# A change to a kernel

A Trainium2 kernel in raw Bass. Each change is traced through the code before it is run; then its result is given, and at the end why.

## The inputs

From the reference program:

~~~python
D_MODEL = 1024
BATCH = 1
SEQ = 1024
DEPTH = 1
DEC_BATCH = 8
DEC_SEQ = 1
PAST_LEN = 2048
PAGE_SIZE = 128
HEAD_DIM = 64
N_HEADS_SB = 8
SB_WIDTH = N_HEADS_SB * HEAD_DIM
SB_BLOCK = 128
SB_BIAS_INIT = -6.0
DIL_CONFIGS = ((128, 1), (512, 4), (2048, 16))
N_DIL_GROUPS = len(DIL_CONFIGS)
HEADS_PER_GROUP = 4
DIL_GROUP_WIDTH = HEADS_PER_GROUP * HEAD_DIM
DIL_WIDTH = N_DIL_GROUPS * DIL_GROUP_WIDTH
IN_SPLITS = (SB_WIDTH,) * 3 + (DIL_WIDTH,) * 3 + (D_MODEL,) * 2
IN_WIDTH = sum(IN_SPLITS)
ROPE_THETA = 10000.0
RMS_EPS = 1e-6
N_EXPERTS = 64
N_EXPERT_GROUPS = 8
TOPK_GROUPS = 4
TOP_K = 8
D_EXPERT = 256
D_SHARED = 256
ROUTED_SCALE = 2.5
MOE_BLOCK_PROMPT = 128
MOE_BLOCK_SAMPLE = 8
kernel_name = 'hybrid_stickbreak_dilated_moe_step'
F32 = jnp.float32
_drawn_inputs = setup_inputs
def setup_inputs(seed: int = 0) -> dict:
    key = jax.random.key(seed)
    ks = iter(jax.random.split(key, 32))
    def nrm(shape, scale=1.0):
        return jax.random.normal(next(ks), shape, jnp.float32) * scale
    def gain(shape):
        return 1.0 + nrm(shape, 0.02)
    n_pages = PAST_LEN // PAGE_SIZE
    n_used = DEC_BATCH * n_pages
    n_pool = n_used + max(1, n_used // 4)
    inp = {}
    inp['x_prompt'] = nrm((BATCH, SEQ, D_MODEL))
    inp['x_sample'] = nrm((DEC_BATCH, DEC_SEQ, D_MODEL))
    inp['cache_sb_kv'] = nrm((DEPTH, n_pool, PAGE_SIZE, 2, N_HEADS_SB, HEAD_DIM))
    inp['page_table'] = jax.random.permutation(next(ks), n_pool)[:n_used].reshape(DEC_BATCH, n_pages).astype(jnp.int32)
    for g, (win, _) in enumerate(DIL_CONFIGS):
        inp['cache_win%d_kv' % g] = nrm((DEPTH, DEC_BATCH, min(win, PAST_LEN), 2, HEADS_PER_GROUP, HEAD_DIM))
    inp['norm1_g'] = gain((DEPTH, D_MODEL))
    inp['w_in'] = nrm((DEPTH, D_MODEL, IN_WIDTH), D_MODEL ** -0.5)
    inp['qn_g'] = gain((DEPTH, HEAD_DIM))
    inp['kn_g'] = gain((DEPTH, HEAD_DIM))
    inp['sb_bias'] = SB_BIAS_INIT + nrm((DEPTH, N_HEADS_SB), 0.1)
    inp['w_br_a'] = nrm((DEPTH, SB_WIDTH, D_MODEL), SB_WIDTH ** -0.5)
    inp['w_br_b'] = nrm((DEPTH, DIL_GROUP_WIDTH, D_MODEL), DIL_GROUP_WIDTH ** -0.5)
    inp['w_out'] = nrm((DEPTH, D_MODEL, D_MODEL), D_MODEL ** -0.5)
    inp['norm2_g'] = gain((DEPTH, D_MODEL))
    inp['w_router'] = nrm((DEPTH, D_MODEL, N_EXPERTS), D_MODEL ** -0.5)
    inp['router_bias'] = nrm((DEPTH, N_EXPERTS), 0.01)
    inp['w_e_gate'] = nrm((DEPTH, N_EXPERTS, D_MODEL, D_EXPERT), D_MODEL ** -0.5)
    inp['w_e_up'] = nrm((DEPTH, N_EXPERTS, D_MODEL, D_EXPERT), D_MODEL ** -0.5)
    inp['w_e_down'] = nrm((DEPTH, N_EXPERTS, D_EXPERT, D_MODEL), D_EXPERT ** -0.5)
    inp['w_s_gate'] = nrm((DEPTH, D_MODEL, D_SHARED), D_MODEL ** -0.5)
    inp['w_s_up'] = nrm((DEPTH, D_MODEL, D_SHARED), D_MODEL ** -0.5)
    inp['w_s_down'] = nrm((DEPTH, D_SHARED, D_MODEL), D_SHARED ** -0.5)
    return inp
def setup_inputs(seed=0):
    import zlib
    import numpy as np
    out = dict(_drawn_inputs(seed))
    spreads = {}
    factors = {'qn_g': 3.554, 'kn_g': 3.178}
    for name, (base, spread) in spreads.items():
        noise = np.random.default_rng([zlib.crc32(name.encode()), seed]).standard_normal(out[name].shape)
        drawn = base * np.exp(spread * noise) if base else spread * noise
        out[name] = __import__('jax').numpy.asarray(drawn.astype(out[name].dtype))
    for name, factor in factors.items():
        out[name] = (out[name] * factor).astype(out[name].dtype)
    return out
~~~

## The kernel

This version passes the check below. Parts that the changes do not touch are left out, as marked.

~~~python
import math
from contextlib import ExitStack
import numpy as np
import concourse.bass as bass
from concourse import mybir
ALU = mybir.AluOpType
ACT = mybir.ActivationFunctionType
F32 = mybir.dt.float32
F32R = mybir.dt.float32r
I32 = mybir.dt.int32
AX_X = mybir.AxisListType.X
P = 128
D = 1024
S = 1024
NS = 8
T = S + NS
NT = S // P + 1
# ... lines 18 to 20 left out
HD = 64
SBH = 8
SBW = SBH * HD
WIN = (128, 512, 2048)
# ... lines 25 to 27 left out
GW = GH * HD
DW = NG * GW
KC = D // P
E = 64
# ... lines 32 to 34 left out
TOPK = 8
DE = 256
BLK = 160
QT = 4
TURN = 2
NBLK = -(-((T * TOPK + E * (BLK - 1)) // BLK) // TURN) * TURN
# ... lines 41 to 55 left out
def build(nc, a, o):
# ... lines 57 to 61 left out
    scratch = dict(
        ht=dram("ht_scratch", [P, KC * T]),
        samp=dram("samp_scratch", [NS, 3 * SBW + 3 * DW]),
        dv=dram("dv_scratch", [S, DW]),
        znew=dram("znew_scratch", [NS, NG * GH]),
        mde=dram("mde_scratch", [NS * NG * GH, 3]),
        od=dram("od_scratch", [NG, T, GW + 2 * GH]),
        x1=dram("x1_scratch", [T, D]),
        x2=dram("x2_scratch", [T + BLK, D]),
        sz=dram("sz_scratch", [P, NS * NPAGES * SBH]),
        h2=dram("h2_scratch", [T + BLK, D]),
        table=dram("table_scratch", [(E * -(-T // BLK) + 1) * BLK, 2], I32),
    )
    with ExitStack() as ctx:
        sb = lambda name, shape, dt=F32: ctx.enter_context(nc.sbuf_tensor(name, shape, dt))
        held = []
        def semaphore(name):
            held.append(nc.alloc_semaphore(name=name))
            return held[-1]
# ... lines 81 to 87 stand in the diff
            branches = ctx.enter_context(ExitStack())
            odT = branches.enter_context(nc.sbuf_tensor("odT", [P, GW // P, T], F32))
            phase_windows(nc, a, o, scratch, ident, turned, odT)
            oT = branches.enter_context(nc.sbuf_tensor("oT", [P, SBH // 2, T], F32))
            phase_stick(nc, a, o, scratch, ident, turned, oT)
            nc.clear_and_free_semaphores(held)
            nc.all_engine_barrier()
            phase_gate(nc, a, o, scratch, turned, oT, odT)
# ... lines 96 to 102 stand in the diff
    items = plan_projection()
    NI = len(items)
    NSTAGE = 4
# ... lines 106 to 114 left out
    assert len(CHUNK_AT) == NCH
# ... lines 116 to 118 left out
    with ExitStack() as ctx:
        sb = lambda name, shape, dt=F32: ctx.enter_context(nc.sbuf_tensor(name, shape, dt))
        sem = sc["semaphore"]
# ... lines 122 to 206 left out
        def stores(i):
# ... lines 208 to 212 left out
            if n in (1, 2):
                dst = (sb_prompt[0, 0, r0:r0 + P, n - 1] if t < NT - 1 else sb_sample[0, :, 0, n - 1])
# ... lines 215 to 231 left out
        with nc.Block() as block:
            @block.sync
            def _(sp):
# ... lines 235 to 238 left out
                def load_keys(n):
# ... lines 240 to 242 left out
                    if c == 0:
                        sp.dma_start(q[:, s % 2, :], sc["samp"][s:s + 1, 0:SBW].broadcast_to([P, SBW])).then_inc(q_in[s % 2], 16)
                    for j in range(GP):
                        pg = sp.value_load(pages[0:1, n * GP + j:n * GP + j + 1], min_val=0, max_val=n_pool - 1)
                        sp.dma_start(kbuf[:, n % NKB, j, :], pool_kv[bass.ds(pg, 1), :, 0, :].rearrange("n p d -> (n p) d")).then_inc(k_in[n % NKB], 16)
                load_x(0)
                sp.dma_start(gain[:, :], a["norm1_g"].broadcast_to([P, D])).then_inc(gain_in, 16)
# ... lines 250 to 254 left out
                sp.dma_start(qkgain[:, 0, :], a["qn_g"].broadcast_to([P, HD])).then_inc(rope_in, 16)
                sp.dma_start(qkgain[:, 1, :], a["kn_g"].broadcast_to([P, HD])).then_inc(rope_in, 16)
# ... lines 257 to 265 left out
                for i in range(NI):
                    t = items[i]["t"]
                    if plan[i]:
# ... lines 269 to 273 left out
                        for dst, c0, w in plan[i]:
                            sp.dma_start(dst, stage[:m, i % NSTAGE, c0:c0 + w]).then_inc(stored[i % NSTAGE], 16)
# ... lines 276 to 290 left out
            def _(pool):
                pool.memset(eps[:, :], EPS).then_inc(eps_set, 1)
                def low_w(u):
                    pool.wait_ge(w_hi_ready, u + 1)
                    pool.tensor_tensor(w_lo(u), w_raw(u), w_hi(u).bitcast(F32), ALU.subtract).then_inc(w_lo_pool, 1)
                for u in range(KC):
                    low_w(u)
                for i in range(NI):
                    k, t = divmod(i, NT)
                    if k < NK - 1 and t == NT - 1:
                        for c in range(POOL_LOW):
                            low_w((k + 1) * KC + c)
                    if not items[i]["normed"]:
                        continue
                    m = rows_of(t)
                    pool.wait_ge(stage_ready, i + 1)
                    if n_normed[i]:
                        pool.wait_ge(sqr_used, n_normed[i])
                    s_ = stage[:m, i % NSTAGE, :]
                    pool.tensor_tensor(sqr[:m, :], s_, s_, ALU.mult).then_inc(sqr_ready, 1)
            @block.scalar
            def _(act):
# ... lines 313 to 317 left out
                def split_w(u):
# ... lines 319 to 325 left out
                    act.activation(w_hi(u), w_raw(u), ACT.Copy).then_inc(w_hi_ready, 1)
                def square(t):
# ... lines 328 to 331 left out
                    act.activation(rms[:m, t:t + 1], ss[:m, t:t + 1], ACT.Sqrt, scale=1.0 / D, bias=eps[:m, :]).then_inc(rms_ready, 1)
                def take_hT(t):
# ... lines 334 to 338 left out
                    act.activation(rawT(t), pH[:, :].rearrange("p (c t) -> p c t", t=P)[:, :, :m], ACT.Copy).then_inc(raw_ready, 1)
                    act.wait_ge(raw_ready, t + 1)
                    act.activation(hT_hi[:, :, t * P:t * P + m], rawT(t), ACT.Copy).then_inc(hi_ready, 1)
# ... lines 342 to 352 left out
                for i in range(NI + 3):
# ... lines 354 to 365 left out
                    if i < NI:
# ... lines 367 to 375 left out
                        scale = HD ** -0.5 if items[i]["n"] == 0 else 1.0
                        act.activation(stage[:m, i % NSTAGE, :w], pP[:m, i % 4, :w], ACT.Copy, scale=scale).then_inc(stage_ready, 1)
                    j = i - 1
                    if 0 <= j < NI and items[j]["normed"]:
                        m = rows_of(items[j]["t"])
                        act.wait_ge(sqr_used, n_normed[j + 1])
                        act.activation(hrms[:m, :], hss[:m, :], ACT.Sqrt, scale=1.0 / HD, bias=eps[:m, :]).then_inc(hrms_ready, 1)
                    j = i - 3
                    if j >= 0 and items[j]["turned"]:
# ... lines 385 to 390 left out
                        act.activation(turned[:, TURN_BASE[n]:TURN_BASE[n] + 4, t * P:(t + 1) * P],
                                       pT[:, n_turned[j] % 2, :].rearrange("p (c t) -> p c t", t=P),
                                       ACT.Copy).then_inc(turn_copied, 1)
            @block.vector
            def _(dve):
# ... lines 396 to 474 left out
            def _(pe):
# ... lines 476 to 521 left out
def phase_stick(nc, a, o, sc, ident, turned, oT):
    QC = 512
    R = 2
# ... lines 525 to 551 left out
    with ExitStack() as ctx:
        sb = lambda name, shape, dt=F32: ctx.enter_context(nc.sbuf_tensor(name, shape, dt))
        sem = sc["semaphore"]
# ... lines 555 to 558 left out
        before = sb("before", [P, P])
# ... lines 560 to 621 left out
        with nc.Block() as block:
            @block.sync
            def _(sp):
                sp.dma_start(pages[:, :], a["page_table"].rearrange("s (n a) -> a (s n)", a=1)).then_inc(pages_in, 16)
                sp.dma_start(bias[:, :], a["sb_bias"].broadcast_to([P, SBH])).then_inc(consts_in, 16)
                sp.dma_start(ntri[:, :], a["ntri"]).then_inc(consts_in, 16)
                sp.dma_start(nones[:, :], a["nones"]).then_inc(consts_in, 16)
                sp.dma_start(before[:, :], a["before"]).then_inc(consts_in, 16)
                sp.dma_start(v[:, :, :], o[2][0, 0, :, 1].rearrange("(t p) h d -> p t (h d)", p=P)).then_inc(v_in, 16)
                sp.dma_start(s_z[:, :, :, :].rearrange("p s a h -> p (s a h)"), sc["sz"]).then_inc(z_in, 16)
                sp.wait_ge(pages_in, 16)
                for m in range(NS * NPC):
                    if m >= NVB:
                        sp.wait_ge(s_v_used, m - NVB + 1)
                    for j in range(GP):
                        pg = sp.value_load(pages[0:1, m * GP + j:m * GP + j + 1], min_val=0, max_val=n_pool - 1)
                        sp.dma_start(vbuf[:, m % NVB, j, :], pool_kv[bass.ds(pg, 1), :, 1, :].rearrange("n p d -> (n p) d")).then_inc(vs_in[m % NVB], 16)
            @block.vector
            def _(dve):
# ... lines 641 to 715 left out
            def _(pool):
# ... lines 717 to 724 left out
                for i in range(TICKS):
                    if i < NI:
# ... lines 727 to 734 left out
                        dst, old, s_ = later[:, kk], later[:, 1 - kk], soft[:, i % R]
# ... lines 736 to 764 left out
            def _(act):
# ... lines 766 to 808 left out
            def _(pe):
# ... lines 810 to 887 left out
def phase_windows(nc, a, o, sc, ident, turned, odT):
# ... lines 889 to 919 left out
    with ExitStack() as ctx:
        sb = lambda name, shape, dt=F32: ctx.enter_context(nc.sbuf_tensor(name, shape, dt))
        sem = sc["semaphore"]
# ... lines 923 to 1000 left out
        with nc.Block() as block:
            @block.sync
            def _(sp):
# ... lines 1004 to 1047 left out
            def _(pe):
# ... lines 1049 to 1112 left out
            def _(act):
                for i in range(STEPS):
                    if i < NI:
                        nk = items[i]["nk"]
                        act.wait_ge(nmax_ready, i + 1)
                        if i >= PR:
                            act.wait_ge(packed_out[i % PR], out_value[i - PR])
                        for h in range(GH):
                            last = act.activation(e[:, i % ER, h, :nk * P], e[:, i % ER, h, :nk * P], ACT.Exp, bias=nmax[:, i % ER, h:h + 1],
                                                  accum_out=packed[:, i % PR, GW + GH + h:GW + GH + h + 1])
                        last.then_inc(e_ready, 1)
                    j = i - 1
                    if 0 <= j < NI:
                        nk = items[j]["nk"]
                        act.wait_ge(eT_psum, j + 1)
                        if j >= 2:
                            act.wait_ge(pv_done, j - 1)
                        act.activation(eT[:, j % 2, :GH * nk * P], pT[:, :GH * nk * P], ACT.Copy).then_inc(eT_ready, 1)
                    if i == ZE:
                        act.wait_ge(smax_ready, 1)
                        act.activation(zt[:, :], zt[:, :], ACT.Exp, bias=smax[:, :], accum_out=mde[:, 1:2]).then_inc(se_ready, 1)
                    for t in tile_at(i, WEIGH):
                        m = rows_of(t)
                        act.wait_ge(wg_sub, t + 1)
                        act.activation(wg[:m, t % 2, :, :], wg[:m, t % 2, :, :], ACT.Exp).then_inc(wg_ready, 1)
                    for t in tile_at(i, TURN_M):
                        m = rows_of(t)
                        act.wait_ge(mixed_psum, t + 1)
                        act.activation(odT[:, :, t * P:t * P + m], pM[:, :2 * P].rearrange("p (c t) -> p c t", c=2)[:, :, :m],
                                       ACT.Copy).then_inc(odT_ready, 1)
            @block.vector
            def _(dve):
# ... lines 1145 to 1158 left out
                for i in range(STEPS):
                    if i < NI:
# ... lines 1161 to 1170 left out
                        dve.tensor_tensor(e[:, i % ER, :, :nk * P].rearrange("p (a b) n -> p b a n", b=2), pS[:, :, :, :nk * P],
                                          mask.unsqueeze(1).unsqueeze(1).broadcast_to([P, 2, GH // 2, nk * P]), ALU.add).then_inc(s_masked, 1)
# ... lines 1173 to 1218 left out
                    for t in tile_at(i, MIX):
# ... lines 1220 to 1226 left out
                        dve.tensor_tensor(w, w, den[:m, :].unsqueeze(1).broadcast_to([m, NG, GH]), ALU.mult).then_inc(share_ready, 1)
                    for t in tile_at(i, WEIGH):
# ... lines 1229 to 1235 left out
                        dve.tensor_tensor(wg[:m, t % 2, :, :], cb[:, :, GW:GW + GH], top[:m, :].unsqueeze(1).broadcast_to([m, NG, GH]), ALU.subtract).then_inc(wg_sub, 1)
            @block.gpsimd
            def _(pool):
# ... lines 1239 to 1248 left out
                def mix(t):
# ... lines 1250 to 1253 left out
                    for g in range(NG):
                        pool.tensor_tensor(part[:m, g, :].rearrange("p (h d) -> p h d", d=HD), comb[:m, t % 2, g, :GW].rearrange("p (h d) -> p h d", d=HD),
                                           wg[:m, t % 2, g, :].unsqueeze(2).broadcast_to([m, GH, HD]), ALU.mult).then_inc(part_step, 1)
# ... lines 1257 to 1274 left out
def phase_gate(nc, a, o, sc, turned, oT, odT):
# ... lines 1276 to 1285 left out
    with ExitStack() as ctx:
        sb = lambda name, shape, dt=F32: ctx.enter_context(nc.sbuf_tensor(name, shape, dt))
        sem = sc["semaphore"]
# ... lines 1289 to 1313 left out
        with nc.Block() as block:
            @block.sync
            def _(sp):
                def load_w(m):
                    f, k = divmod(m, 2)
                    if m >= RW:
                        sp.wait_ge(w_lo_ready, m - RW + 1)
                    c0 = G0 + k * D + f * P
                    sp.dma_start(w_raw[:, m % RW], w_view[:, :, c0:c0 + P]).then_inc(w_in[m % RW], 16)
                def load_h(piece):
                    n, c0, c1 = PIECES[piece]
                    cols = slice(n * NC, (n + 1) * NC)
                    sp.dma_start(h_raw[:, n, c0:c1, :], sc["ht"].rearrange("p (c t) -> p c t", c=KC)[:, c0:c1, cols]).then_inc(h_in[piece], 16)
                load_w(0)
                load_h(0)
                load_h(1)
                load_w(1)
                sp.dma_start(wa, a["w_br_a"][0].rearrange("(c p) n -> p c n", p=P)).then_inc(br_in, 16)
                sp.dma_start(wb, a["w_br_b"][0].rearrange("(c p) n -> p c n", p=P)).then_inc(br_in, 16)
                load_h(2)
                load_w(2)
                load_h(3)
                for m in range(RW, NU):
                    load_w(m)
            @block.tensor
            def _(pe):
                for i in range(NI):
                    f, n = divmod(i, 3)
                    cols = slice(n * NC, (n + 1) * NC)
                    if f == 0:
                        pe.wait_ge(h_lo_ready, n + 1 if n == 0 else n + 2)
                    if i >= 2:
                        pe.wait_ge(half_ready, 2 * (i - 1))
                    for k in range(2):
                        m = 2 * f + k
                        r = m % RW
                        if n == 0:
                            pe.wait_ge(w_lo_ready, m + 1)
                        for c in range(KC):
                            if i == 0 and k == 0 and c == KC // 2:
                                pe.wait_ge(h_lo_ready, 2)
                            pe.matmul(pG[:, i % 2, k, :NC], w_hi[:, r, c, :], hT_hi[:, c, cols], start=(c == 0), stop=False)
                            pe.matmul(pG[:, i % 2, k, :NC], w_hi[:, r, c, :], hT_lo[:, c, cols], start=False, stop=False)
                            last = pe.matmul(pG[:, i % 2, k, :NC], w_lo[:, r, c, :], hT_hi[:, c, cols], start=False, stop=(c == KC - 1))
                    last.then_inc(gates_ready, 1)
                    if i == 0:
                        pe.wait_ge(br_in, 32)
                    for k, (w, x, nk) in enumerate(((wa, oT, SBW // P), (wb, odT, GW // P))):
                        for c in range(nk):
                            last = pe.matmul(pG[:, i % 2, 2 + k, :NC], w[:, c, f * P:(f + 1) * P], x[:, c, cols],
                                             start=(c == 0), stop=(c == nk - 1))
                    last.then_inc(br_ready, 1)
            @block.scalar
            def _(act):
                def split(m):
# ... lines 1369 to 1371 left out
                    act.activation(w_hi[:, m % RW], w_raw[:, m % RW], ACT.Copy).then_inc(w_hi_ready, 1)
                def split_h(piece):
                    n, c0, c1 = PIECES[piece]
                    act.wait_ge(h_in[piece], 16)
                    act.activation(hT_hi[:, c0:c1, n * NC:(n + 1) * NC], h_raw[:, n, c0:c1, :], ACT.Copy).then_inc(h_hi_ready, 1)
                def move_windows(s):
                    for g in range(NG):
                        src = caches[g][0, s].rearrange("w a h d -> (w a h d)")[2 * GW:]
                        dst = win_s[g][0, s].rearrange("w a h d -> (w a h d)")[:(WIN[g] - 1) * 2 * GW]
                        act.dma_start(dst.rearrange("(p n) -> p n", p=P), src.rearrange("(p n) -> p n", p=P)).then_inc(copies_out, 16)
# ... lines 1382 to 1402 left out
            def _(dve):
                def low(m):
                    dve.wait_ge(w_hi_ready, m + 1)
                    dve.tensor_tensor(w_lo[:, m % RW], w_raw[:, m % RW], w_hi[:, m % RW].bitcast(F32), ALU.subtract).then_inc(w_lo_ready, 1)
                def low_h(piece):
                    n, c0, c1 = PIECES[piece]
                    dve.wait_ge(h_hi_ready, piece + 1)
                    dve.tensor_tensor(hT_lo[:, c0:c1, n * NC:(n + 1) * NC], h_raw[:, n, c0:c1, :],
                                      hT_hi[:, c0:c1, n * NC:(n + 1) * NC].bitcast(F32), ALU.subtract).then_inc(h_lo_ready, 1)
                low(0)
                low_h(0)
                low_h(1)
                low(1)
                low_h(2)
                for i in range(NI):
                    f, n = divmod(i, 3)
                    if i == 1:
                        low_h(3)
                    if f < KC - 1 and n >= 1:
                        low(2 * f + 1 + n)
                    dve.wait_ge(br_ready, i + 1)
                    dve.wait_ge(sig_ready, i + 1)
                    if i >= 2:
                        dve.wait_ge(mix_ready, i - 1)
                    for k in range(2):
                        dve.tensor_tensor(half[:, i % 2, k, :], sig[:, i % 2, k, :], pG[:, i % 2, 2 + k, :NC], ALU.mult).then_inc(half_ready, 1)
            @block.gpsimd
            def _(pool):
                for i in range(NI):
                    f, n = divmod(i, 3)
                    pool.wait_ge(half_ready, 2 * (i + 1))
                    pool.tensor_tensor(mixT[:, f, n * NC:(n + 1) * NC], half[:, i % 2, 0, :], half[:, i % 2, 1, :], ALU.add).then_inc(mix_ready, 1)
def phase_out_route(nc, a, o, sc, ident, turned, expert_row, slot_info):
# ... lines 1436 to 1447 left out
    x2 = late[:, 2 * D:4 * D].rearrange("p (n d) -> p n d", d=D)
# ... lines 1449 to 1466 left out
    with ExitStack() as ctx:
        sb = lambda name, shape, dt=F32: ctx.enter_context(nc.sbuf_tensor(name, shape, dt))
        sem = sc["semaphore"]
# ... lines 1470 to 1477 left out
        zero = h2[:BLK // 5, 1, :]
# ... lines 1479 to 1487 left out
        before = sb("before_r", [P, P])
# ... lines 1489 to 1514 left out
        count = sb("count", [P, E])
# ... lines 1516 to 1522 left out
        pY = ctx.enter_context(nc.psum_tensor("pY", [P, 2, D], F32))
# ... lines 1524 to 1535 left out
        zero_out = sem("o_zero_out")
# ... lines 1537 to 1568 left out
        slots_ready = sem("r_slots_ready")
        xs_in = [sem(f"h_x_in{i}") for i in range(2)]
        x2_out = [sem(f"h_stored{i}") for i in range(2)]
# ... lines 1572 to 1577 left out
        with nc.Block() as block:
            @block.sync
            def _(sp):
                for c in range(KC):
                    sp.dma_start(wo[:, c, :], a["w_out"][0, c * P:(c + 1) * P, :]).then_inc(w_in[c], 16)
                sp.dma_start(gain, a["norm2_g"].broadcast_to([P, D])).then_inc(gain_in, 16)
                for dst, src in ((before[:, :], a["before"]), (ones[:, :], a["ones"]), (earlier[:, :, :], a["earlier"]),
                                 (number[:, :], a["number"]), (tokid[:, :], a["tokid"]), (turn_first[:, :], a["turn_first"]),
                                 (rbias[:, :], a["router_bias"].broadcast_to([P, E]))):
                    sp.dma_start(dst, src).then_inc(consts_in, 16)
# ... lines 1588 to 1594 stand in the diff
                for t in range(NT + 1):
                    if t < NT:
                        m = rows_of(t)
# ... lines 1598 to 1605 left out
                    if t >= 1:
                        u = t - 1
                        m = rows_of(u)
                        sp.wait_ge(h2_ready, u + 1)
                        sp.dma_start(sc["x1"][u * P:u * P + m, :], x[:m, u % 2, :]).then_inc(stored[u % 2], 16)
# ... lines 1611 to 1617 stand in the diff
                        m = rows_of(t)
                        if t >= 2:
                            sp.wait_ge(x2_ready, t - 1)
                        sp.dma_start(xs[:m, t % 2, :], sc["x1"][t * P:t * P + m, :]).then_inc(xs_in[t % 2], 16)
                    if t >= 1:
# ... lines 1623 to 1629 stand in the diff
            def _(pool):
                pool.memset(fill, 0).then_inc(fill_zero, 1)
                pool.memset(eps[:, :], EPS).then_inc(set_up, 1)
                pool.memset(zero, 0.0).then_inc(set_up, 1)
                pool.wait_ge(fill_out, 32)
                for t in range(NT):
                    m = rows_of(t)
                    pool.wait_ge(dest_ready, t + 1)
                    pool.wait_ge(pairs_ready, t + 1)
                    for k in range(TOPK):
                        j = t * TOPK + k
                        pool.indirect_dma_start(sc["table"], bass.IndirectOffsetOnAxis(ap=dest[:m, j:j + 1], axis=0),
                                                pairs[:m, j, :], None).then_inc(scattered, 16)
                pool.wait_ge(where_ready, 1)
                pool.wait_ge(mlo_ready, NT)
                pool.wait_ge(scattered, 16 * NT * TOPK)
                pool.indirect_dma_start(table, None, by_block, bass.IndirectOffsetOnAxis(ap=where[:NBLK, 0:1], axis=0)).then_inc(table_in, 16)
            @block.tensor
            def _(pe):
# ... lines 1649 to 1719 left out
                pe.matmul(pR[0:1, :NBLK], eb[:NBLK, 1:2], ident[:NBLK, :NBLK], start=True, stop=True).then_inc(eb_psum, 1)
# ... lines 1721 to 1725 left out
                pe.transpose(pT[:, 3 * P:3 * P + NBLK], tail_weight, ident[:NBLK, :NBLK]).then_inc(table_psum, 1)
                pe.wait_ge(silu_ready, NGU)
                pe.wait_ge(hid_ready, NGU)
                for t in range(NT):
# ... lines 1730 to 1732 left out
                    for k in range(2):
                        for f in range(NF):
                            last = pe.matmul(pY[:m, t % 2, k * 512:(k + 1) * 512], hid[:, f, t * P:t * P + m], wd[:, f, k * 512:(k + 1) * 512],
                                             start=(f == 0), stop=(f == NF - 1))
                    last.then_inc(shared_ready, 1)
            @block.scalar
            def _(act):
                def high_mix(t):
# ... lines 1741 to 1743 left out
                    act.activation(mix_hi[:, t % 2, :, :m], mixT[:, :, t * P:t * P + m], ACT.Copy).then_inc(mhi_ready, 1)
                high_mix(0)
                for c in range(KC):
                    act.wait_ge(w_in[c], 16)
                    act.activation(wo_hi[:, c, :], wo[:, c, :], ACT.Copy).then_inc(whi_ready, 1)
                high_mix(1)
                act.wait_ge(set_up, 2)
                for b in range(NT + 2):
                    if b < NT:
                        m = rows_of(b)
                        act.wait_ge(x1_ready, b + 1)
# ... lines 1755 to 1761 stand in the diff
                        act.wait_ge(ss_ready, b + 1)
                        act.activation(rms[:m, b:b + 1], ss[:m, b:b + 1], ACT.Sqrt, scale=1.0 / D, bias=eps[:m, :]).then_inc(rms_ready, 1)
# ... lines 1764 to 1766 left out
                    if 0 <= u < NT:
                        m = rows_of(u)
                        act.wait_ge(h2T_psum, u + 1)
                        act.activation(h2T[:, :, u * P:u * P + m], pT[:, :].rearrange("p (c t) -> p c t", t=P)[:, :, :m], ACT.Copy).then_inc(h2T_ready, 1)
# ... lines 1771 to 1778 left out
                for i in range(NGU):
# ... lines 1780 to 1783 left out
                    act.activation(up[:, i % 2, :], pG[:, i % 2, 1, :NC], ACT.Copy).then_inc(silu_ready, 1)
            @block.vector
            def _(dve):
# ... lines 1787 to 1844 left out
                def count_blocks():
# ... lines 1846 to 1864 left out
                    dve.tensor_scalar(expert_row[0:1, NBLK:], turns[0:1, :], -2.0, None, ALU.add).then_inc(row_ready, 1)
# ... lines 1866 to 1885 left out
                for b in range(NT + 4):
# ... lines 1887 to 1892 left out
                    if b < NT:
# ... lines 1894 to 1897 left out
                        dve.tensor_tensor(xt, pY[:m, b % 2, :], xt, ALU.add).then_inc(x1_ready, 1)
# ... lines 1899 to 1911 left out
                for q in range(QT):
                    dve.tensor_copy(tail_weight[:, q * (BLK - P):(q + 1) * (BLK - P)], slot_weight[:, P:])
                    last = dve.tensor_scalar(tail_rows[:, q * (BLK - P):(q + 1) * (BLK - P)], tablef[:, P:], float(QT), float(q), ALU.mult, ALU.add)
                last.then_inc(tablef_ready, 1)
                dve.wait_ge(eb_psum, 1)
                dve.tensor_copy(expert_row[0:1, :NBLK], pR[0:1, :NBLK]).then_inc(row_ready, 1)
                hidden(NGU - 1)
                dve.wait_ge(table_psum, 1)
                dve.tensor_copy(slot_info[:, :, 0], pT[:, :NBLK]).then_inc(slots_ready, 1)
                dve.tensor_copy(slot_info[:, :, 1], pT[:, P:P + NBLK]).then_inc(slots_ready, 1)
                dve.tensor_copy(slot_info[:, :, 2].bitcast(F32), pT[:, 2 * P:2 * P + NBLK]).then_inc(slots_ready, 1)
                dve.tensor_copy(slot_info[:, :, 3].bitcast(F32), pT[:, 3 * P:3 * P + NBLK]).then_inc(slots_ready, 1)
                for t in range(NT):
                    m = rows_of(t)
                    dve.wait_ge(shared_ready, t + 1)
                    dve.wait_ge(xs_in[t % 2], 16 * (t // 2 + 1))
                    if t >= 2:
# ... lines 1929 to 1934 stand in the diff
    NF = DE // P
    TAIL = BLK - P
    QW = D // QT
    JC = KC // QT
# ... lines 1939 to 1945 stand in the diff
        sem = sc["semaphore"]
        w = sb("w_e", [P, 2, 3, KC * DE])
# ... lines 1948 to 1954 stand in the diff
        xT = sb("xT", [P, 2, KC, BLK])
        silu = sb("silu_e", [P, NF, BLK])
# ... lines 1957 to 1971 stand in the diff
        xT_ready = sem("e_xT_ready")
        whi_ready = sem("e_whi_ready")
        wlo_ready = sem("e_wlo_ready")
# ... lines 1975 to 1980 left out
        y_copied = sem("e_y_copied")
        def seen(it, j, back):
            return not isinstance(it, int) or it * U + j >= back
        with nc.Block() as block:
            def load_last(eng):
                assert T * TOPK > 2 * U * BLK
                return eng.value_load(expert_row[0:1, NBLK:NBLK + 1], min_val=1, max_val=NBLK // U - 2) + 1
            @block.sync
            def _(sp):
                def body(it):
                    for j in range(U):
                        r = j % 2
                        e = sp.value_load(expert_row[0:1, bass.ds(it * U + j, 1)], min_val=0, max_val=E - 1)
                        for k in range(3):
                            if seen(it, j, 2):
                                sp.wait_ge(y_ready if k == 2 else gu_ready, it * U + (j - 1))
                            sp.dma_start(w[:, r, k, :], w_views[k][bass.ds(e, 1)].rearrange("e p n -> (e p) n")).then_inc(w_in[k][r], 16)
                body(0)
                with sp.Fori(1, load_last(sp) + 1) as it:
                    body(it)
            @block.gpsimd
            def _(pool):
                def gather(it, j):
                    r = j % 2
                    if seen(it, j, 2):
                        pool.wait_ge(x_psum, it * (3 * U) + 3 * (j - 1))
                    pool.tensor_copy(index[:, r, :], slot_info[:, bass.ds(it * U + j, 1), 0:2]).then_inc(index_ready, 1)
                    pool.wait_ge(index_ready, it * U + (j + 1))
                    pool.nop(nofuse=True)
                    pool.indirect_dma_start(rows[:, r, :], None, sc["h2"], bass.IndirectOffsetOnAxis(ap=index[:, r, 0:1], axis=0)).then_inc(rows_in[r], 16)
                    pool.indirect_dma_start(tail[:, r, :], None, h2_quarters, bass.IndirectOffsetOnAxis(ap=index[:, r, 1:2], axis=0)).then_inc(rows_in[r], 16)
                def aim(it, j):
                    pool.tensor_copy(target[:, j % 2, :], slot_info[:, bass.ds(it * U + j, 1), :]).then_inc(target_ready, 1)
                def scatter(it, j):
# ... lines 2015 to 2027 stand in the diff
                        if old is not None:
                            aim(old, j)
                            scatter(old, j)
# ... lines 2031 to 2034 left out
                    body(it, it - LAG)
                for n in range(LAG):
# ... lines 2037 to 2043 stand in the diff
                def turn_rows(it, j, q):
                    r = j % 2
                    if q == 0:
                        pe.wait_ge(rows_in[r], it * (U * 16) + 32 * (j // 2 + 1))
                    if seen(it, j, 1):
# ... lines 2049 to 2057 left out
                def gate_up(it, j, turn_next):
                    r = j % 2
                    pe.wait_ge(xT_ready, it * (3 * U) + (3 * j + 3))
                    if seen(it, j, 1):
# ... lines 2062 to 2072 left out
                def down(it, j):
# ... lines 2074 to 2076 left out
                    if seen(it, j, 1):
                        pe.wait_ge(y_copied, it * (2 * U) + 2 * j)
# ... lines 2079 to 2103 left out
            @block.scalar
            def _(act):
                def w_high(it, j):
                    r = j % 2
                    act.wait_ge(w_in[2][r], it * (U * 8) + 16 * (j // 2 + 1))
                    if seen(it, j, 2):
                        act.wait_ge(y_ready, it * U + (j - 1))
                    act.activation(whi[:, r, :], w[:, r, 2, :], ACT.Copy).then_inc(whi_ready, 1)
                def gate(it, j):
                    r = j % 2
                    act.wait_ge(gu_ready, it * U + (j + 1))
                    act.activation(silu[:, :, :].rearrange("p f t -> p (f t)"), pG[:, 0, :NF * BLK], ACT.Silu).then_inc(silu_ready, 1)
                def hid_high(it, j):
                    r = j % 2
                    act.wait_ge(hid_ready, it * U + (j + 1))
                    if seen(it, j, 2):
                        act.wait_ge(y_ready, it * U + (j - 1))
                    act.activation(hhi[:, r, :, :], hid[:, r, :, :P], ACT.Copy).then_inc(hhi_ready, 1)
# ... lines 2122 to 2131 stand in the diff
                        gate(it, j)
                        hid_high(it, j)
                        if which != "first" or j > 0:
# ... lines 2135 to 2140 left out
            @block.vector
            def _(dve):
                def take_rows(it, j, q):
                    r = j % 2
                    dve.wait_ge(x_psum, it * (3 * U) + (3 * j + q + 1))
                    if seen(it, j, 2):
# ... lines 2147 to 2149 left out
                    else:
                        dve.tensor_copy(xT[:, r, :, P:].rearrange("p (q c) t -> p q c t", c=JC),
                                        pX[:, q, :JC * P].rearrange("p (c q t) -> p q c t", c=JC, q=QT)).then_inc(xT_ready, 1)
# ... lines 2153 to 2158 left out
                def gate(it, j):
                    r = j % 2
                    dve.wait_ge(silu_ready, it * U + (j + 1))
                    if seen(it, j, 2):
                        dve.wait_ge(y_ready, it * U + (j - 1))
                    dve.tensor_tensor(hid[:, r, :, :].rearrange("p f t -> p (f t)"), silu[:, :, :].rearrange("p f t -> p (f t)"),
                                      pG[:, 1, :NF * BLK], ALU.mult).then_inc(hid_ready, 1)
# ... lines 2166 to 2178 left out
                    take_rows(0, 0, q)
                body(0, "first")
                last = load_last(dve)
# ... lines 2182 to 2196 stand in the diff
_OUTS = ([(1, S, D), (NS, 1, D), (1, 1, S, 2, SBH, HD), (1, NS, 1, 2, SBH, HD)]
         + [s for w in WIN for s in ((1, 1, min(w, S), 2, GH, HD), (1, NS, w, 2, GH, HD))])
def shape_constants():
# ... lines 2200 to 2206 left out
    c["earlier"] = np.broadcast_to((g[None, :] < g[:, None]).astype(np.float32), (P, EG, EG)).copy()
    tok = np.arange(NT)[None, :] * P + i
    c["valid"] = (tok < T).astype(np.float32)
    c["tokid"] = tok.astype(np.int32)
    c["turn_first"] = np.broadcast_to(np.arange(0, NBLK, TURN, dtype=np.float32), (P, NBLK // TURN)).copy()
# ... lines 2212 to 2215 left out
    share = DIL[2] // (S // P)
# ... lines 2217 to 2240 left out
~~~

## The check

Each version is built for the chip and then run in the instruction-level simulator with its race detector on. The run must end, and the outputs must be finite and agree with the reference within bounds. A version can fail by a data race, a semaphore race, a deadlock, NaN or inf, wrong values, a read of memory that it has not written, or a refusal by the build. The simulator fills memory that was never written with NaN and refuses most reads of bytes that still belong to an earlier tile.

## Change 1, to the kernel above

~~~diff
--- before.py
+++ after.py
@@ -81,7 +81,7 @@
         scratch["semaphore"] = semaphore
         ident = sb("ident", [P, P])
         expert_row = sb("expert_row", [1, NBLK + 1], I32)
-        slot_info = sb("slot_info", [P, NBLK, 4], I32)
+        slot_info = sb("slot_info", [P, NBLK, 6], I32)
         with ExitStack() as attention:
             turned = attention.enter_context(nc.sbuf_tensor("turned", [P, 20, S], F32))
             phase_project(nc, a, o, scratch, ident, turned)
@@ -96,7 +96,6 @@
             branches.close()
             phase_out_route(nc, a, o, scratch, ident, turned, expert_row, slot_info)
         phase_experts(nc, a, o, scratch, ident, expert_row, slot_info)
-        phase_finish(nc, a, o, scratch)
 def phase_project(nc, a, o, sc, ident, turned):
     (y_prompt, y_sample, sb_prompt, sb_sample, win0_p, win0_s, win1_p, win1_s, win2_p, win2_s) = o
     win_p, win_s = (win0_p, win1_p, win2_p), (win0_s, win1_s, win2_s)
@@ -1588,7 +1587,6 @@
                 sp.dma_start(wr[:, :, :], a["w_router"][0].rearrange("(p c) n -> p c n", c=KC)).then_inc(wr_in, 16)
                 sp.wait_ge(set_up, 2)
                 sp.dma_start(sc["h2"][T:, :].rearrange("(p n) d -> p n d", n=5), zero.unsqueeze(1).broadcast_to([BLK // 5, 5, D])).then_inc(zero_out, 16)
-                sp.dma_start(sc["x2"][T:, :].rearrange("(p n) d -> p n d", n=5), zero.unsqueeze(1).broadcast_to([BLK // 5, 5, D])).then_inc(zero_out, 16)
                 sp.wait_ge(fill_set, 1)
                 sp.dma_start(by_block[:EXTRA, :].rearrange("(n b) x -> b n x", n=QT), fill.unsqueeze(1).broadcast_to([FILL, QT, 2 * BLK])).then_inc(fill_out, 16)
                 sp.dma_start(by_block[EXTRA:EXTRA + 1, :], fill[0:1, :]).then_inc(fill_out, 16)
@@ -1611,7 +1609,7 @@
                         sp.dma_start(sc["h2"][u * P:u * P + m, :], h2[:m, u % 2, :]).then_inc(stored[u % 2], 16)
                 for i in range(2):
                     sp.wait_ge(stored[i], 32 * len(range(i, NT, 2)))
-                sp.wait_ge(zero_out, 32)
+                sp.wait_ge(zero_out, 16)
                 sp.wait_ge(mlo_ready, NT)
                 for t in range(NT + 1):
                     if t < NT:
@@ -1623,7 +1621,8 @@
                         u = t - 1
                         m = rows_of(u)
                         sp.wait_ge(x2_ready, u + 1)
-                        sp.dma_start(sc["x2"][u * P:u * P + m, :], x2[:m, u % 2, :]).then_inc(x2_out[u % 2], 16)
+                        dst = o[0][0, u * P:u * P + m, :] if u < NT - 1 else o[1][:, 0]
+                        sp.dma_start(dst, x2[:m, u % 2, :]).then_inc(x2_out[u % 2], 16)
                 for i in range(2):
                     sp.wait_ge(x2_out[i], 16 * len(range(i, NT, 2)))
             @block.gpsimd
@@ -1755,7 +1754,7 @@
                         if b == 0:
                             act.wait_ge(fill_out, 32)
                         if b == 1:
-                            act.wait_ge(zero_out, 32)
+                            act.wait_ge(zero_out, 16)
                         if b >= 2:
                             act.wait_ge(h2T_psum, b - 1)
                         act.activation(h2[:m, b % 2, :], x[:m, b % 2, :], ACT.Square, accum_out=ss[:m, b:b + 1]).then_inc(ss_ready, 1)
@@ -1929,6 +1928,9 @@
                         dve.wait_ge(x2_out[t % 2], 16 * (t // 2))
                     dve.tensor_tensor(x2[:m, t % 2, :], pY[:m, t % 2, :], xs[:m, t % 2, :], ALU.add).then_inc(x2_ready, 1)
                 dve.wait_ge(slots_ready, 4)
+                dve.tensor_scalar(slot_info[:, :, 4], slot_info[:, :, 0], S, None, ALU.bitwise_xor).then_inc(slots_ready, 1)
+                dve.tensor_scalar(slot_info[:, :, 5], slot_info[:, :, 1], QT * S, None, ALU.bitwise_xor).then_inc(slots_ready, 1)
+                dve.wait_ge(slots_ready, 6)
                 dve.wait_ge(row_ready, 2)
 def phase_experts(nc, a, o, sc, ident, expert_row, slot_info):
     U = TURN
@@ -1939,7 +1941,10 @@
     LAG = 2
     assert QT * TAIL == P
     h2_quarters = sc["h2"].rearrange("t (q n) -> (t q) n", q=QT)
-    x2_quarters = sc["x2"].rearrange("t (q n) -> (t q) n", q=QT)
+    assert S & (S - 1) == 0 and T + BLK <= 2 * S
+    prompt_out, sample_out = o[0][0], o[1][:, 0]
+    prompt_quarters = prompt_out.rearrange("t (q n) -> (t q) n", q=QT)
+    sample_quarters = sample_out.rearrange("t (q n) -> (t q) n", q=QT)
     w_views = [a[n][0].rearrange("e (p c) f -> e p (c f)", p=P) for n in ("w_e_gate", "w_e_up", "w_e_down")]
     with ExitStack() as ctx:
         sb = lambda name, shape, dt=F32: ctx.enter_context(nc.sbuf_tensor(name, shape, dt))
@@ -1948,7 +1953,7 @@
         whi = sb("w_e_hi", [P, 2, NF * D], F32R)
         wlo = sb("w_e_lo", [P, 2, NF * D], F32R)
         index = sb("index", [P, 2, 2], I32)
-        target = sb("target", [P, 2, 4], I32)
+        target = sb("target", [P, 2, 6], I32)
         scale = target[:, :, :].bitcast(F32)
         rows = sb("rows", [P, 2, D])
         tail = sb("rows_tail", [P, 2, QW])
@@ -1957,15 +1962,16 @@
         hid = sb("hid_e", [P, 2, NF, BLK])
         hhi = sb("hid_hi", [P, 2, NF, P], F32R)
         hlo = sb("hid_lo", [P, 2, NF, P], F32R)
-        y = sb("y_e", [P, D])
-        y_tail = sb("y_tail", [P, QW])
+        y = sb("y_e", [P, 2, D])
+        y_tail = sb("y_tail", [P, 2, QW])
         pX = ctx.enter_context(nc.psum_tensor("pX", [P, 3, 512], F32))
         pG = ctx.enter_context(nc.psum_tensor("pG_e", [P, 2, 512], F32))
         pY = ctx.enter_context(nc.psum_tensor("pY_e", [P, D], F32))
         pQ = ctx.enter_context(nc.psum_tensor("pQ_e", [P, 512], F32))
         w_in = [[sem(f"e_w_in{k}{i}") for i in range(2)] for k in range(3)]
         rows_in = [sem(f"e_rows_in{i}") for i in range(2)]
-        y_out = sem("e_y_out")
+        prompt_added = sem("e_prompt_added")
+        sample_added = sem("e_sample_added")
         index_ready = sem("e_index_ready")
         target_ready = sem("e_target_ready")
         x_psum = sem("e_x_psum")
@@ -2015,13 +2021,15 @@
                     r = j % 2
                     pool.wait_ge(target_ready, it * U + (j + 1))
                     pool.wait_ge(y_copied, it * (2 * U) + 2 * (j + 1))
-                    if seen(it, j, 1):
-                        pool.wait_ge(y_out, it * (U * 32) + 32 * j)
-                    pool.nop(nofuse=True)
-                    pool.indirect_dma_start(sc["x2"], bass.IndirectOffsetOnAxis(ap=target[:, r, 0:1], axis=0), y[:, :], None,
-                                            compute_op=ALU.add).then_inc(y_out, 16)
-                    pool.indirect_dma_start(x2_quarters, bass.IndirectOffsetOnAxis(ap=target[:, r, 1:2], axis=0), y_tail[:, :], None,
-                                            compute_op=ALU.add).then_inc(y_out, 16)
+                    for added, rows_to, quarters_to, count, c in ((prompt_added, prompt_out, prompt_quarters, S, 0),
+                                                                  (sample_added, sample_out, sample_quarters, NS, 4)):
+                        if seen(it, j, 1):
+                            pool.wait_ge(added, it * (U * 32) + 32 * j)
+                        pool.nop(nofuse=True)
+                        pool.indirect_dma_start(rows_to, bass.IndirectOffsetOnAxis(ap=target[:, r, c:c + 1], axis=0), y[:, r, :], None,
+                                                bounds_check=count - 1, oob_is_err=False, compute_op=ALU.add).then_inc(added, 16)
+                        pool.indirect_dma_start(quarters_to, bass.IndirectOffsetOnAxis(ap=target[:, r, c + 1:c + 2], axis=0), y_tail[:, r, :], None,
+                                                bounds_check=QT * count - 1, oob_is_err=False, compute_op=ALU.add).then_inc(added, 16)
                 def body(it, old):
                     for j in range(U):
                         gather(it, j)
@@ -2037,7 +2045,9 @@
                     for j in range(U):
                         aim(last - (LAG - 1 - n), j)
                         scatter(last - (LAG - 1 - n), j)
-                pool.wait_ge(y_out, last * (U * 32) + U * 32)
+                pool.wait_ge(prompt_added, last * (U * 32) + U * 32)
+                pool.nop(nofuse=True)
+                pool.wait_ge(sample_added, last * (U * 32) + U * 32)
                 pool.nop(nofuse=True)
             @block.tensor
             def _(pe):
@@ -2122,10 +2132,13 @@
                 def put(it, j):
                     act.wait_ge(y_ready, it * U + (j + 1))
                     act.wait_ge(target_ready, it * U + (j + 1))
-                    if seen(it, j, 1):
-                        act.wait_ge(y_out, it * (U * 32) + 32 * j)
-                    act.activation(y[:, :], pY[:, :], ACT.Copy, scale=scale[:, j % 2, 2:3]).then_inc(y_copied, 1)
-                    act.activation(y_tail[:, :], pQ[:, :QW], ACT.Copy, scale=scale[:, j % 2, 3:4]).then_inc(y_copied, 1)
+                    r = j % 2
+                    if seen(it, j, 2):
+                        act.wait_ge(prompt_added, it * (U * 32) + 32 * (j - 1))
+                        act.nop(nofuse=True)
+                        act.wait_ge(sample_added, it * (U * 32) + 32 * (j - 1))
+                    act.activation(y[:, r, :], pY[:, :], ACT.Copy, scale=scale[:, r, 2:3]).then_inc(y_copied, 1)
+                    act.activation(y_tail[:, r, :], pQ[:, :QW], ACT.Copy, scale=scale[:, r, 3:4]).then_inc(y_copied, 1)
                 def body(it, which):
                     for j in range(U):
                         w_high(it, j)
@@ -2182,15 +2195,6 @@
                 with dve.Fori(1, last) as it:
                     body(it, "middle")
                 body(last, "last")
-def phase_finish(nc, a, o, sc):
-    sem = sc["semaphore"]
-    copied = sem("c_copied")
-    with nc.Block() as block:
-        @block.sync
-        def _(sp):
-            sp.dma_start(o[0][0].rearrange("(p n) d -> p (n d)", p=P), sc["x2"][:S, :].rearrange("(p n) d -> p (n d)", p=P)).then_inc(copied, 16)
-            sp.dma_start(o[1][:, 0], sc["x2"][S:T, :]).then_inc(copied, 16)
-            sp.wait_ge(copied, 32)
 _INS = ['x_prompt', 'x_sample', 'cache_sb_kv', 'page_table', 'cache_win0_kv', 'cache_win1_kv', 'cache_win2_kv',
         'norm1_g', 'w_in', 'qn_g', 'kn_g', 'sb_bias', 'w_br_a', 'w_br_b', 'w_out', 'norm2_g', 'w_router', 'router_bias',
         'w_e_gate', 'w_e_up', 'w_e_down', 'w_s_gate', 'w_s_up', 'w_s_down']
~~~

### Trace

1. Hunks in order.
- `slot_info` grows from 4 to 6 int32 columns; the `phase_finish` call goes.
- The zero-fill DMA of `sc["x2"][T:]` goes; `zero_out` loses 16; the SP and ACT waits drop from 32 to 16.
- The x2 store goes to `o[0]` rows (u < 8) or `o[1][:, 0]` (u = 8); `x2_out` is unchanged.
- Two DVE `bitwise_xor` ops write `slot_info` columns 4, 5 from columns 0, 1; `slots_ready` reaches 6.
- New views `prompt_out`, `sample_out` and their quarters; `target` has 6 columns; `y`, `y_tail` get two slots.
- `y_out` becomes `prompt_added` and `sample_added`.
- `scatter` issues four accumulating indirect DMAs with `bounds_check`; the final waits cover both semaphores.
- `put` writes slot r and waits two blocks back.
- `phase_finish` and `copied` are removed.

2. `zero_out`. One DMA remains with `.then_inc(zero_out, 16)`, so the final value is 16 and both waits are met by that DMA alone. `zero` is `h2[:32, 1, :]`; ACT overwrites slot 1 at b = 1 after `act.wait_ge(zero_out, 16)`, which covers the only reader left.

3. The stores to the outputs. NT = 9. u = 0..7 write 128 rows of `o[0][0]`; u = 8 has 8 rows, and `o[1][:, 0]` is [8, 1024], matching `x2[:8, 0, :]`. The closing waits are `x2_out[0] >= 80` and `x2_out[1] >= 64`. Are these stores complete before the first accumulate? They are awaited on SP inside the block of `phase_out_route`, and the scatters stand in the next block. The block-exit code is not printed; the waits themselves hold SP until every store has landed. All 1032 output rows are written before any add reads them.

4. The xor ops, ordering. Columns 0 and 1 are written by the DVE copies that increment `slots_ready`; `dve.wait_ge(slots_ready, 4)` stands directly before the first xor, so the same-engine read-after-write has its semaphore. The two xors write different columns and neither reads the other's output. `dve.wait_ge(slots_ready, 6)` follows, before the block ends. Columns 4, 5 are written over all 128 partitions and all NBLK rows, so `aim`'s copy of `slot_info[:, ds, :]` reads six written columns.

5. The xor ops, values. Input and output are both int32 in SBUF, one SBUF input. The Trainium skill, "DVE: scalar operands, raw-bit mode, write accounting and state across instructions", states that XOR is exact in bit-vector mode and that the immediate is a raw 32-bit pattern. The code passes the Python ints 1024 and 4096; how the builder encodes them is not printed.
- Prompt row 5: 5 ^ 1024 = 1029 > 7, skipped for the sample output; column 0 = 5 ≤ 1023 lands in the prompt output.
- Sample row 1027: column 0 exceeds 1023, skipped; 1027 ^ 1024 = 3, kept.
- Filler rows 1032..1191 (the span of `h2[T:]`): column 0 exceeds 1023; xor gives 8..167 > 7, skipped in both. The lines that set the row numbers in `fill` are left out.
- Quarters, 4·row + q: prompt 0..4095 become 4096..8191 > 31; sample 4096..4127 become 0..31, bound `QT * count - 1` = 31; filler 4128..4767 become 32..671, skipped.
The new assert holds: 1024 is a power of two and 1192 ≤ 2048.

6. Shapes. `prompt_quarters` is [4096, 256], `sample_quarters` [32, 256], `y_tail[:, r, :]` is [128, 256]. `o[1][:, 0]` has row step 1024, so the `(t q)` merge is contiguous. The `scale` columns 2 and 3 keep their positions inside the six. SBUF grows by 4 KiB + 1 KiB for `y`, `y_tail`, 16 bytes for `target`, and NBLK × 8 bytes for `slot_info`: NBLK = (8256 + 10176) // 160 = 115, rounded to 116, so 928 bytes in every phase. The full totals cannot be formed from the printed lines. Semaphores: one replaced by two, `copied` freed, net zero.

7. Scatter counts. With U = 2 and block b = it·2 + j, each block adds 32 to each semaphore, so after block b both stand at 32(b+1). The wait before block b is `it * 64 + 32 * j` = 32b.
- b = 0: the value is 0. b = 1: 32. b = 2: 64. A middle block b = 41: 1312.
- Final: `last * 64 + 64` = 32(2·last + 2), the count after block 2·last + 1.
Can different increments meet a wait? Block b's DMAs on a semaphore are issued only after Pool saw 32b on it, so at that wait only blocks below b contribute, and 32b is their full count. Whether a DMA whose indices are all skipped still increments by 16 under `oob_is_err=False`, the Trainium skill does not say; the skill's "DMA: Bandwidth & Descriptors" page states that on SWDGE all 16 engines post their +1 whatever the transfer shape.

8. Overlap of accumulates. That page warns that an accumulate beside another access of the same bytes loses writes unless the earlier semaphore is awaited. Prompt adds of block b wait for prompt adds of b−1; sample likewise. Prompt and sample are separate tensors, so prompt b beside sample b−1 touches nothing in common. Inside a block, main rows and tail rows are different slots of one expert, hence different tokens; filler indices are now dropped by the bounds check.

9. `put` and slot r. Block b writes slot b%2 of `y` and `y_tail`, last read by block b−2's four DMAs. The wait is `it*64 + 32*(j-1)` = 32(b−1), the count after block b−2. b = 2: 32, block 0. b = 3: 64, block 1. For b = 0, 1 with integer it, `seen(0, j, 2)` is false. In a loop it ≥ 1, so the value is never negative. Could block b−1's increments fill 32(b−1)? They are issued only after Pool's wait for that same value, so the value is first reached by blocks ≤ b−2 alone. Both semaphores are awaited before either activation.

10. `y` read side. `pool.wait_ge(y_copied, it*4 + 2*(j+1))` = 2(b+1) precedes all four DMAs and covers both activations of block b.

11. `target` reuse. `aim(b+2)` overwrites `target[:, r]`. ACT's scale reads of block b are behind Pool's `y_copied` wait in `scatter(b)`. The DMA index reads of block b: `scatter(b+1)` now waits on `prompt_added >= 32(b+1)` and `sample_added >= 32(b+1)`, both on Pool before `aim(b+2)`, so all four DMAs of block b are complete.

12. `y_copied` ambiguity. ACT may now run one block further ahead: `put(b+1)` needs `target_ready >= b+2`, from `aim(b+1)`, which Pool issues after its `y_copied` wait for block b. PE's wait for 2b precedes `down(b)`, and `put(b)` needs `y_ready` from it. Each count is reached by one set of increments.

13. Deadlock. `put(b)` needs scatters of b−2, which need `put(b−2)`; `scatter(b)` needs `put(b)` and scatter b−1. The waits are weaker than or equal to the earlier chain, and every edge points to a lower block or an earlier stage. The register-valued waits are separated by `nop(nofuse=True)` on both engines. Lines 2031 to 2034 and 2135 to 2140 are left out.

14. Weighing. No race, miscount or unwritten read follows from the printed lines. The riskiest new accesses are the rewrite of `y[:, r, :]`, closed by the two waits at `32 * (j - 1)`, and the sample scatter through columns 4 and 5, closed by `bounds_check=count - 1` and `bounds_check=QT * count - 1` with the xor mapping of step 5. What stays open is the builder's handling of the xor immediate, of `bounds_check` inside a dynamic loop, and the space total. The forecast is a pass.

Verdict before the run: it passes the check (chance of passing: 66 in 100).

### Result

The version passed the check. It also gave the right result on a Trainium2 chip.

## Why change 1 passed

A near version deadlocked:

~~~text
DeadlockException: Deadlock detected!
simulate(): machine quiescent with 12 timeline(s) still parked — deadlock:
  The program has branches, so an instruction said to be still to come may never run.
  Core 0: ACT is stuck at I-15559 (Activation, kernel.py:1760): o_zero_out (Sem134) is 16 and must be >= 32. Everything found on this core that adds to it has run; SP I-14363 (DMACopy, kernel.py:1589) is the last in program order.
[cut]
~~~

From that version to this one:

~~~diff
--- before.py
+++ after.py
@@ -1755,5 +1755,5 @@
                             act.wait_ge(fill_out, 32)
                         if b == 1:
-                            act.wait_ge(zero_out, 32)
+                            act.wait_ge(zero_out, 16)
                         if b >= 2:
                             act.wait_ge(h2T_psum, b - 1)
~~~

The change removes one of the two DMAs that incremented `zero_out`, the zero-fill of `sc["x2"][T:, :]`. What remains is the fill of `sc["h2"][T:, :]` with `.then_inc(zero_out, 16)`, so the semaphore ends at 16. Two waits depend on that total, one on SP and one on ACT. The rule comes from the code: a wait may not exceed the sum of the increments left.

The ACT wait is the easier one to miss, since it stands in the `b == 1` branch, away from the removed DMA. The near version kept `act.wait_ge(zero_out, 32)`, and its message shows the result: ACT is stuck at I-15559, `o_zero_out` is 16 and must be at least 32, and everything that adds to it has run, with SP I-14363 the last. `act.wait_ge(zero_out, 16)` is the line that keeps it right. In the kernel before the change, 32 was met by two DMAs of 16.

What the wait stands in front of: `zero` is `h2[:BLK // 5, 1, :]`, the fill's source, and the `Square` activation at b = 1 overwrites that slot. The Trainium skill, "DMA: Bandwidth & Descriptors", states that only the full 16 means the data has landed.

The trace in hindsight. Step 2 decided it: one DMA left, final value 16, both waits lowered, `zero` still guarded.

One sentence of step 13 is too wide: not all register-valued waits are separated by `nop(nofuse=True)`. In `put` the waits on `y_ready`, `target_ready` and `prompt_added` follow one another with no nop between them, as do those on `target_ready`, `y_copied` and `prompt_added` in `scatter`; a nop stands between the waits on `prompt_added` and `sample_added`.

The result settles the doubts of step 14: the xor immediates, `bounds_check` inside the dynamic loop and the SBUF total all built and gave right values, on a chip as well. It also settles step 7's question, since the counts were reached with indices skipped under `oob_is_err=False`.

Resting on left-out lines: step 3 (block exit), step 5 (filler rows taken as 1032..1191, the lines that set the row numbers in `fill` not printed), step 8 (tail rows as different tokens), step 9 (the lowest wait value in the loop, as the calls of `put` are not printed), steps 12 and 13 (PE `down`, loop bodies).

To carry over. When a change removes a DMA that shares a semaphore with another, recount the total and find every wait on that semaphore on every engine. Check also what each wait guards, so that the new value is both reachable and still the full count of the DMA that remains.
